# A change to a kernel

A Trainium2 kernel in raw Bass. Each change is traced through the code before it is run; then its result is given, and at the end why.

## The inputs

From the reference program:

~~~python
D_MODEL = 1024
BATCH = 1
SEQ = 512
DEPTH = 1
GRID_W = 64
CTX_LEN = 256
N_MIXERS = 4
EPS = 1e-6
N_MOD = 6
FNET_GROUPS = 4
FNET_GROUP_DIM = D_MODEL // FNET_GROUPS
NA_HEADS = 16
NA_HEAD_DIM = D_MODEL // NA_HEADS
NA_WIN_ROWS = 8
NA_WIN_COLS = 16
SG_CHUNK = 128
SG_GROUPS = 4
SG_DIM = D_MODEL
SG_GROUP_DIM = SG_DIM // SG_GROUPS
ATT_HEADS = 16
ATT_KV_HEADS = 4
ATT_GROUP = ATT_HEADS // ATT_KV_HEADS
ATT_HEAD_DIM = D_MODEL // ATT_HEADS
ATT_Q_BLOCK = 128
ROPE_THETA = 10000.0
FFN_DIM = 2816
FFN_CONV = 3
CONV_WIDTH = D_MODEL
CONV_K = 3
RET_HEADS = 4
RET_QK_DIM = D_MODEL // RET_HEADS
RET_V_DIM = 2 * RET_QK_DIM
RET_QK = RET_HEADS * RET_QK_DIM
RET_V = RET_HEADS * RET_V_DIM
CHUNK = 128
ROPE_BASE = 10000.0
D_FF = -(-8 * D_MODEL // (3 * 256)) * 256
IN_SIZES = (CONV_WIDTH, CONV_WIDTH, CONV_WIDTH, RET_QK, RET_QK, RET_V, RET_V, D_MODEL, D_MODEL)
N_IN = sum(IN_SIZES)
_drawn_inputs = setup_inputs
def setup_inputs(seed=0):
    out = dict(first_inputs(seed))
    for name, value in second_inputs(seed + 1).items():
        if name != "x":
            out[name + "_2"] = value
    return out
def setup_inputs(seed=0):
    import zlib
    import numpy as np
    out = dict(_drawn_inputs(seed))
    spreads = {}
    factors = {'b_mod': 3.503,
     'g_norm_mix': 8.0,
     'g_norm_ffn': 6.199,
     'b_ffn_conv': 21.598,
     'g_ret_2': 3.775}
    for name, (base, spread) in spreads.items():
        noise = np.random.default_rng([zlib.crc32(name.encode()), seed]).standard_normal(out[name].shape)
        drawn = base * np.exp(spread * noise) if base else spread * noise
        out[name] = jnp.asarray(drawn.astype(out[name].dtype))
    for name, factor in factors.items():
        out[name] = (out[name] * factor).astype(out[name].dtype)
    return out
~~~

## The kernel

This version passes the check below. Parts that the changes do not touch are left out, as marked.

~~~python
from contextlib import ExitStack
import numpy as np
import concourse.bass as bass
from concourse import mybir
P = 128
D = 1024
T = 512
KT = D // P
TT = T // P
FF = 2816
FT = FF // P
GROUP = 256
HEADS, QK, V = 4, 256, 512
QT, VT = QK // P, V // P
EPS = 1e-6
PANEL = 8 * P
RAW, SPLIT = 4, 2
MOD_STEPS = 2
MOD_LOADS = KT // MOD_STEPS
MOD_AFTER = {2: 2, 4: 3, 7: 4}
PAIR = 2
OUT_POOL = 5
QUAD = 4
DOWN = FT // 2
REL = T + (TT - 1) * P
FNET = 0
UP = [FNET + KT, 0]
DN = [UP[0] + PAIR * FT, 0]
MIX = DN[0] + 2 * DOWN
GATE = MIX + 3 * KT
HEAD0 = GATE + 2 * KT
HEAD1 = HEAD0 + 2 * QT + VT + KT + VT
HEADP = 2 * QT + VT + VT + VT
ROUT = HEAD1 + (HEADS - 1) * HEADP
WO = ROUT + VT
UP[1] = WO + KT
DN[1] = UP[1] + PAIR * FT
PANELS = DN[1] + 2 * DOWN
ADDED = np.cumsum([0, KT - 2, KT - 1, KT - 1, KT - 2]).tolist()
XC, GB, GC, WQ, WK, WV, GSW, GA, GR = np.cumsum([0, D, D, D, D, D, 2 * D, 2 * D, D]).tolist()
VECTORS = [("c", KT), ("b_mod", 6 * KT), ("g_norm_mix", KT),
           ("g_norm_ffn", KT), ("g_final", KT),
# ... lines 43 to 48 left out
COLS = _n
EARLY = AT["g_norm_ffn"]
S_XR, S_DFT, S_DFTD, S_U = 0, 8, 12, 14
S_CONV, S_RET, S_MERGE, S_Q, S_K, S_V, S_S = 0, 0, 4, 8, 10, 12, 16
# ... lines 53 to 63 left out
    made = {"dft_tokens": dft_tokens, "dft_features": dft_features, "rope": rope, "relative": relative}
    return {n: np.ascontiguousarray(v.astype(np.float32)) for n, v in made.items()}
def build(nc, t, out):
    F32, F32R = mybir.dt.float32, mybir.dt.float32r
    ALU, ACT = mybir.AluOpType, mybir.ActivationFunctionType
    MUL, ADD, SUB = ALU.mult, ALU.add, ALU.subtract
    ds = bass.ds
    ctx = ExitStack()
    with ctx:
        def sb(name, shape, dt=F32):
            return ctx.enter_context(nc.sbuf_tensor(name, shape, dt))
        def sem(name):
            return ctx.enter_context(nc.semaphore(name))
        res = sb("res", [P, KT, T])
        act_hi, act_lo = sb("act_hi", [P, KT, T], F32R), sb("act_lo", [P, KT, T], F32R)
        wide_hi, wide_lo = sb("wide_hi", [P, FT, T], F32R), sb("wide_lo", [P, FT, T], F32R)
        gates = sb("gates", [P, 2 * KT, T])
        raw = sb("raw", [P, RAW, PANEL])
        w_hi, w_lo = sb("w_hi", [P, SPLIT, PANEL], F32R), sb("w_lo", [P, SPLIT, PANEL], F32R)
        tmp = sb("tmp", [P, 7, T])
# ... lines 84 to 87 left out
        mod = sb("mod", [P, 6 * KT])
        gain_ffn, gain_12 = sb("gain_ffn", [P, KT]), sb("gain_12", [P, KT])
        small = sb("small", [P, 8, TT])
        eps, eps_squared, zero = sb("eps", [P, 1]), sb("eps_squared", [P, 1]), sb("zero", [P, 1])
        ones = sb("ones", [P, P])
        eps_ones = sb("eps_ones", [P, P])
        ps = ctx.enter_context(nc.psum_tensor("ps", [P, 8, T], F32))
# ... lines 95 to 104 left out
        def col(name, i=0):
            return cols[:, ds(i + AT[name] - EARLY, 1)]
        def early_cols(name, i, n):
            return early[:, AT[name] + i:AT[name] + i + n]
        def late_cols(name, n):
            return cols[:, AT[name] - EARLY:AT[name] - EARLY + n]
        def u_tile(m):
            return tmp[:, 0, :] if m == 0 else ps[:, m % 7, :]
        def f32(ap):
            return ap.bitcast(F32)
# ... lines 115 to 137 left out
        hi_made, split_done, panel_used = sem("hi_made"), sem("split_done"), sem("panel_used")
# ... lines 139 to 145 left out
        res_scaled, keys_done, key_scale_made = sem("res_scaled"), sem("keys_done"), sem("key_scale_made")
        u_done, u0_copied, u_hi_made, u_made = sem("u_done"), sem("u0_copied"), sem("u_hi_made"), sem("u_made")
        f_ready, f_done, f_q_copied, f_made, f_hi_made = sem("f_ready"), sem("f_done"), sem("f_q_copied"), sem("f_made"), sem("f_hi_made")
        act_ready = sem("act_ready")
        fnet_done, fnet_free = sem("fnet_done"), sem("fnet_free")
        res_squared, squares_added = sem("res_squared"), sem("squares_added")
        norm_summed, norm_std, norm_rstd = sem("norm_summed"), sem("norm_std"), sem("norm_rstd")
        normed, norm_hi_made = sem("normed"), sem("norm_hi_made")
        up_done, conv_step, silu_made, prod_made, prod_hi_made, wide_ready = (
            [sem(f"{n}{f}") for f in range(2)]
            for n in ("up_done", "conv_step", "silu_made", "prod_made", "prod_hi_made", "wide_ready"))
        dn_done, dn_free = [sem("dn_done0"), sem("dn_done1")], [sem("dn_free0"), sem("dn_free1")]
        mix_done, mix_step, mix_free, mix_hi_made, mix_ready = (
            sem(n) for n in ("mix_done", "mix_step", "mix_free", "mix_hi_made", "mix_ready"))
# ... lines 160 to 169 left out
            sem(n) for n in ("gsw_done", "gsw_scaled", "gsw_silu", "o_gated", "ret_made", "ret_hi_made", "ret_ready"))
        merge_hi_made, merge_ready = sem("merge_hi_made"), sem("merge_ready")
        wo_done, wo_free = sem("wo_done"), sem("wo_free")
        out_gained, out_made, out_made_pool, out_stored = (sem(n) for n in ("out_gained", "out_made", "out_made_pool", "out_stored"))
        block = ctx.enter_context(nc.Block())
        @block.sync
        def _(sp):
# ... lines 177 to 181 left out
            def panel(p, slot, src, blocks, first=False):
                if not first:
                    sp.wait_ge(split_done, p - RAW + 1)
                dst = raw[:, slot, :].rearrange("p (k n) -> p k n", k=blocks)
                sp.dma_start(dst, src).then_inc(raw_loaded[slot], 16)
            def mod_chunk(c):
                for k in range(0, KT, MOD_STEPS):
                    at = mod_place(c, k)
                    if at is None:
                        sp.wait_ge(xr_made, TT)
                        sp.wait_ge(xr_hi_made, TT)
                    before = [(b, j) for b in range(c) for j in range(KT) if at is not None and mod_place(b, j) == at]
                    if before:
                        b, j = before[-1]
                        sp.wait_ge(mod_step, b * KT + j + MOD_STEPS)
                    sp.dma_start(mod_weights(c, k, MOD_STEPS), view(t["w_mod"], KT)[:, k:k + MOD_STEPS, c * D:(c + 1) * D]
                                 ).then_inc(mod_loaded(c, k)[0], 16)
# ... lines 199 to 295 left out
            for m in range(KT):
                panel(WO + m, (WO + m) % RAW, w_o[:, :, m * P:(m + 1) * P], KT)
            ffn_panels(1, t["w_ff_down_2"])
            made = {m: (out_made, m + 1) if m < OUT_POOL else (out_made_pool, m - OUT_POOL + 1) for m in range(KT)}
            for m in (0, 1, 5, 2, 3, 6, 4, 7):
                sp.wait_ge(*made[m])
                sp.dma_start(out[m * P:(m + 1) * P, :], gates[:, m, :]).then_inc(out_stored, 16)
            sp.wait_ge(out_stored, 16 * KT)
        @block.gpsimd
        def _(pool):
            nc.gpsimd.memset(ones[:, :], 1.0).then_inc(consts_set, 1)
            nc.gpsimd.memset(zero[:, :], 0.0).then_inc(consts_set, 1)
            nc.gpsimd.memset(eps[:, :], EPS).then_inc(consts_set, 1)
# ... lines 309 to 334 left out
            with pool.Fori(1, PANELS // RAW) as i:
                for u in range(RAW):
                    split(i * RAW + u, u, u % SPLIT, i * 16 + 16)
            for m in range(OUT_POOL, KT):
                pool.wait_ge(out_gained, m + 1)
                pool.wait_ge(norm_rstd, 4)
                nc.gpsimd.tensor_tensor(gates[:, m, :], gates[:, m, :], tmp[:, 2, :], MUL).then_inc(out_made_pool, 1)
        @block.tensor
        def _(pe):
            mm = nc.tensor.matmul
            def product(o, w, wl, a, al, start, stop, opens=False):
                ins = mm(o, w, a, start=start, stop=False)
                if opens:
                    ins.then_inc(panel_used, 1)
                mm(o, wl, a, start=False, stop=False)
                return mm(o, w, al, start=False, stop=stop)
            def w_block(two, b, n=P):
                return w_hi[:, two, b * n:(b + 1) * n], w_lo[:, two, b * n:(b + 1) * n]
            def tile(o, p, two, a_hi, a_lo, ready=None, k=KT, part=0, parts=1):
                if part == 0:
                    pe.wait_ge(split_done, p + 1)
                for b in range(k):
                    if ready:
                        pe.wait_ge(ready[0], ready[1] + b + 1)
                    ins = product(o, *w_block(two, parts * b + part), a_hi[:, b, :], a_lo[:, b, :], b == 0, b == k - 1,
                                  opens=not (isinstance(p, int) and p == 0) and part == 0 and b == 0)
                return ins
            def dft_tokens(tiles):
                for k in range(TT):
                    if tiles[0] == 0:
# ... lines 365 to 390 left out
            for m in range(KT):
# ... lines 392 to 397 left out
                for part, (c0, n) in enumerate(((0, half + 2), (half, half))):
                    for k in range(2):
                        sl = slice(part * GROUP + e * P, part * GROUP + (e + 1) * P)
                        ins = product(ps[:, 1 + 2 * (m % 3) + part, 0:n], wide_hi[:, S_DFTD + k, sl], wide_lo[:, S_DFTD + k, sl],
                                      wide_hi[:, S_U + 2 * g + k, c0:c0 + n], wide_lo[:, S_U + 2 * g + k, c0:c0 + n],
                                      k == 0, k == 1)
                ins.then_inc(f_done, 1)
            pe.wait_ge(f_made, 3 * KT)
            for m in range(KT):
                if m == 7:
                    pe.wait_ge(fnet_free, 1)
                tile(ps[:, m % 7, :], FNET + m, m % 2, act_hi, act_lo, (f_ready, 0) if m == 0 else None
                     ).then_inc(fnet_done, 1)
                if m in MOD_AFTER:
                    mod_sums(MOD_AFTER[m])
            def norm(n, banks):
                pe.wait_ge(squares_added, ADDED[n + 1])
                if len(banks) == 2:
                    mm(ps[:, banks[1], :], ones[:, :], tmp[:, 1, :], start=True, stop=False)
                    mm(ps[:, banks[1], :], eps_ones[:, :], tmp[:, 0, :], start=False, stop=True)
                last = ADDED[n + 1] - ADDED[n] == KT - 1
                ins = mm(ps[:, banks[0], :], ones[:, :], tmp[:, 0, :], start=True, stop=last)
                if not last:
                    pe.wait_ge(res_squared, (n + 1) * KT)
                    ins = mm(ps[:, banks[0], :], ones[:, :], tmp[:, 1, :], start=False, stop=True)
                ins.then_inc(norm_summed, 1)
            def ffn_up(f, act_base):
                def pair(j, u, first=False):
                    if not first:
                        pe.wait_ge(prod_made[f], j - 1)
                    for s in range(PAIR):
                        tile(ps[:, 2 * u + s, :], j * PAIR + UP[f] + s, s, act_hi, act_lo,
                             (act_ready, act_base) if first and u + s == 0 else None).then_inc(up_done[f], 1)
                        if f == 1 and first and u + s == 0:
                            norm(2, [4])
                for j in range(2):
                    pair(j, j, first=True)
                with pe.Fori(1, FT // 2) as i:
                    for u in range(2):
                        pair(i * 2 + u, u)
            def down_panel(f, q, k, two, p, order, start=False, stop=False, a0=None):
                pe.wait_ge(split_done, p + 1)
                if q == 0:
                    pe.wait_ge(wide_ready[f], k * 2 + 2)
                for n, (o, c) in enumerate(order):
                    a_hi, a_lo = (w[:, k * 2 + c, :] for w in (wide_hi, wide_lo))
                    ins = product(ps[:, 4 * q + o, :], *w_block(two, c * QUAD + o), a_hi, a_lo, start and c == 0, stop and c == 1,
                                  opens=n == 0)
                    if stop and c == 1:
                        ins.then_inc(dn_done[f], 1)
            def ffn_down(f):
                pe.wait_ge(prod_made[f], FT)
                by_c = [(o, c) for c in range(2) for o in range(QUAD)]
                by_o = [(o, c) for o in range(QUAD) for c in range(2)]
                for q in range(2):
                    p = DN[f] + q * DOWN
                    if f == 0 and q == 1:
                        mod_sums(5)
                        pe.wait_ge(mod_read, 4)
                    down_panel(f, q, 0, p % 2, p, by_c, start=True)
                    with pe.Fori(0, (DOWN - 3) // 2) as i:
                        for u in range(2):
                            down_panel(f, q, i * 2 + u + 1, (p + 1 + u) % 2, i * 2 + p + 1 + u, by_c)
                    down_panel(f, q, DOWN - 2, (p + DOWN - 2) % 2, p + DOWN - 2, by_c)
                    down_panel(f, q, DOWN - 1, (p + DOWN - 1) % 2, p + DOWN - 1, by_o, stop=True)
            norm(0, [4])
            ffn_up(0, 0)
            ffn_down(0)
            def conv_tiles(j, u, first=False):
                if not first:
                    pe.wait_ge(mix_free, j - 1)
                for s in range(3):
                    tile(ps[:, (3 + 3 * u + s) % 8, :], j * 3 + MIX + s, (u + s) % 2, act_hi, act_lo,
                         (act_ready, KT) if first and u + s == 0 else None).then_inc(mix_done, 1)
                    if first and u == 0 and s == 1:
                        norm(1, [1, 2])
            pe.wait_ge(dn_free[0], QUAD)
# ... lines 475 to 571 left out
            for m in range(KT):
                if m >= 4:
                    pe.wait_ge(wo_free, m - 3)
                tile(ps[:, 4 + m % 4, :], WO + m, m % 2, wide_hi[:, S_MERGE:S_MERGE + KT, :], wide_lo[:, S_MERGE:S_MERGE + KT, :],
                     (merge_ready, 0) if m == 0 else None).then_inc(wo_done, 1)
            ffn_up(1, 2 * KT)
            ffn_down(1)
            norm(3, [0])
        @block.scalar
        def _(act):
            do = nc.scalar.activation
            def hi_of(dst, src, made, **how):
                do(dst, src, ACT.Identity, **how).then_inc(made, 1)
# ... lines 585 to 627 left out
            do(lgt[:, 1, :], lgt[:, 0, :], ACT.Exp, scale=-1.0).then_inc(lg_exp, 1)
            def load_sqrt():
                do(small[:, 6, 0:1], eps[:, :], ACT.Sqrt)
            def square(n, m):
                if m >= 2:
                    act.wait_ge(squares_added, ADDED[n] + m - 1)
                do(tmp[:, 0 if m == 0 else 1, :], res[:, m, :], ACT.Square).then_inc(res_squared, 1)
            def square_both(m):
                if m >= 3:
                    act.wait_ge(squares_added, ADDED[1] + m - 2)
                s = 0 if m == 0 else 2 if m % 2 else 5
                do(tmp[:, s + 1, :], res[:, m, :], ACT.Square, scale=col("g_final", m))
                do(tmp[:, s, :], res[:, m, :], ACT.Square).then_inc(res_squared, 1)
            def gained_hi(m, gain):
                hi_of(act_hi[:, m, :], res[:, m, :], norm_hi_made, scale=gain)
            def std(n, dst, bank):
                act.wait_ge(norm_summed, n + 1)
                do(dst, ps[:, bank, :], ACT.Sqrt, scale=1.0 / D, bias=eps[:, :]).then_inc(norm_std, 1)
            def ffn_gate(f):
                def pair(j, u):
                    act.wait_ge(conv_step[f], j * 3 + 3 if f == 0 else j * 2 + 1)
                    do(tmp[:, 1, :], tmp[:, 0, :], ACT.Silu).then_inc(silu_made[f], 1)
                    act.wait_ge(prod_made[f], j + 1)
                    do(wide_hi[:, j, :], tmp[:, 2, :], ACT.Identity
                       ).then_inc(prod_hi_made[f], 1)
                with act.Fori(0, FT // 2) as i:
                    for u in range(2):
                        pair(i * 2 + u, u)
            load_sqrt()
            for m in range(KT):
                act.wait_ge(fnet_free, m + 1)
                square(0, m)
            std(0, tmp[:, 2, :], 4)
            for k in range(KT):
                act.wait_ge(normed, k + 1)
                hi_of(act_hi[:, k, :], tmp[:, 5 + k % 2, :], norm_hi_made, bias=mod[:, 3 * KT + k:3 * KT + k + 1])
            ffn_gate(0)
            load_sqrt()
            for m in range(KT):
                act.wait_ge(dn_free[0], m + 1)
                gained_hi(m, gain_12[:, m:m + 1])
                if m < QUAD:
                    square_both(m)
            for m in range(QUAD, KT):
                square_both(m)
            act.wait_ge(norm_summed, 2)
            do(tmp[:, 4, :], ps[:, 2, :], ACT.Sqrt, scale=1.0 / D, bias=eps_squared[:, :]).then_inc(norm_std, 1)
            std(1, tmp[:, 6, :], 1)
            with act.Fori(0, KT // 2) as i:
                for u in range(2):
# ... lines 678 to 730 left out
            load_sqrt()
            for m in range(KT):
                act.wait_ge(wo_free, m + 1)
                gained_hi(m, col("g_ffn_2", m))
                square(2, m)
            std(2, tmp[:, 4, :], 4)
            ffn_gate(1)
            load_sqrt()
            for m in range(KT):
                act.wait_ge(dn_free[1], m + 1)
                square(3, m)
                if m:
                    do(gates[:, m - 1, :], res[:, m - 1, :], ACT.Identity, scale=col("g_final_2", m - 1)).then_inc(out_gained, 1)
            std(3, tmp[:, 2, :], 0)
            do(gates[:, KT - 1, :], res[:, KT - 1, :], ACT.Identity, scale=col("g_final_2", KT - 1)).then_inc(out_gained, 1)
        @block.vector
        def _(dve):
            tt, ts, stt = nc.vector.tensor_tensor, nc.vector.tensor_scalar, nc.vector.scalar_tensor_tensor
            links = [0]
            def link(ins):
                links[0] += 1
                ins.then_inc(chain, 1)
                dve.wait_ge(chain, links[0])
            def lo_of(dst, src, hi, made, ready, n):
                dve.wait_ge(made, n)
                tt(dst, src, f32(hi), SUB).then_inc(ready, 1)
# ... lines 757 to 772 left out
            def mod_chunk(c):
                if c == 2:
                    dve.wait_ge(mod_summed, 1)
                acc = mod_acc(c)
                for k in range(KT):
                    w = mod_weights(c, k)[:, 0, 0:D]
                    if k % MOD_STEPS == 0:
                        dve.wait_ge(*mod_loaded(c, k))
                    if k == 0:
                        ts(acc, w, silu_c[:, 0:1], None, MUL).then_inc(mod_step, 1)
                    else:
                        dve.wait_ge(mod_step, KT * c + k)
                        stt(out=acc, in0=w, scalar=silu_c[:, k:k + 1], in1=acc, op0=MUL, op1=ADD).then_inc(mod_step, 1)
            def mod_columns(c0, c1):
                s = slice(c0 * KT, c1 * KT)
                b = early_cols("b_mod", c0 * KT, (c1 - c0) * KT)
                dve.wait_ge(mod_summed, c1)
                tt(mod[:, s], ps[:, 7, s], b, ADD).then_inc(mod_read, 1)
                dve.wait_ge(mod_read, {2: 1, 3: 2, 5: 3, 6: 4}[c1])
# ... lines 792 to 825 left out
            mod_columns(2, 3)
            dve.wait_ge(cols_loaded, 16)
            link(tt(gain_12[:, :], late_cols("g_final", KT), late_cols("g_mix_2", KT), MUL))
            def add_squares(n, m, both=False):
                if m:
                    s = 1 if not both else 2 if m % 2 else 5
                    dve.wait_ge(res_squared, n * KT + m + 1)
                    if both:
                        tt(tmp[:, 1, :], tmp[:, 1, :], tmp[:, s + 1, :], ADD)
                    tt(tmp[:, 0, :], tmp[:, 0, :], tmp[:, s, :], ADD).then_inc(squares_added, 1)
                    dve.wait_ge(squares_added, ADDED[n] + m)
            def gained_lo(n, m, gain):
                dve.wait_ge(norm_hi_made, n * KT + m + 1)
                stt(out=act_lo[:, m, :], in0=res[:, m, :], scalar=gain, in1=f32(act_hi[:, m, :]), op0=MUL, op1=SUB
                    ).then_inc(act_ready, 1)
            def rstd(n, std, stds):
                dve.wait_ge(norm_std, stds)
                nc.vector.reciprocal(std, std).then_inc(norm_rstd, 1)
                dve.wait_ge(norm_rstd, n + 1)
            dve.wait_ge(xt_loaded, 16)
            for m in range(KT):
                dve.wait_ge(fnet_done, m + 1)
                stt(out=res[:, m, :], in0=ps[:, m % 7, :], scalar=mod[:, 2 * KT + m:2 * KT + m + 1], in1=res[:, m, :],
                    op0=MUL, op1=ADD).then_inc(fnet_free, 1)
                if m:
                    add_squares(0, m - 1)
                if m == 2:
                    mod_chunk(4)
            mod_columns(3, 5)
            link(stt(out=gain_ffn[:, :], in0=mod[:, 4 * KT:5 * KT], scalar=1.0,
                     in1=late_cols("g_norm_ffn", KT), op0=ADD, op1=MUL))
            def ffn_product(f):
                def pair(j, u):
                    dve.wait_ge(up_done[f], j * 2 + 1)
                    g, value = ps[:, 2 * u, :], ps[:, 2 * u + 1, :]
                    if f == 0:
# ... lines 862 to 880 left out
                with dve.Fori(0, FT // 2) as i:
                    for u in range(2):
                        pair(i * 2 + u, u)
            rstd(0, tmp[:, 2, :], 1)
            for k in range(KT + 1):
                if k < KT:
                    if k >= 2:
                        dve.wait_ge(act_ready, k - 1)
                    stt(out=tmp[:, 5 + k % 2, :], in0=res[:, k, :], scalar=gain_ffn[:, k:k + 1], in1=tmp[:, 2, :],
                        op0=MUL, op1=MUL).then_inc(normed, 1)
                if k:
                    dve.wait_ge(norm_hi_made, k)
                    stt(out=act_lo[:, k - 1, :], in0=tmp[:, 5 + (k - 1) % 2, :], scalar=mod[:, 3 * KT + k - 1:3 * KT + k],
                        in1=f32(act_hi[:, k - 1, :]), op0=ADD, op1=SUB).then_inc(act_ready, 1)
            ffn_product(0)
            mod_chunk(5)
            mod_columns(5, 6)
# ... lines 898 to 920 left out
            for m in range(QUAD, KT):
                add_squares(1, m, both=True)
            scale, scale_squared = tmp[:, 4, :], tmp[:, 5, :]
            rstd(1, scale, 2)
            link(tt(scale_squared, scale, scale, MUL))
            with dve.Fori(0, KT // 2) as i:
                for u in range(2):
# ... lines 928 to 946 left out
                    hi, lo = (x[:, j + S_CONV, :] for x in (wide_hi, wide_lo))
                    lo_of(lo, tmp[:, 3, :], hi, mix_hi_made, mix_ready, j + 1)
                    dve.wait_ge(mix_ready, j + 1)
            dve.wait_ge(norm_std, 3)
            link(nc.vector.reciprocal(tmp[:, 6, :], tmp[:, 6, :]))
            for k in range(KT):
                stt(out=res[:, k, :], in0=res[:, k, :], scalar=col("g_final", k), in1=tmp[:, 6, :], op0=MUL, op1=MUL
# ... lines 954 to 1074 left out
                tt(res[:, m, :], ps[:, 4 + m % 4, :], res[:, m, :], ADD).then_inc(wo_free, 1)
                gained_lo(2, m, col("g_ffn_2", m))
                add_squares(2, m)
            rstd(2, tmp[:, 4, :], 4)
            ffn_product(1)
            for m in range(KT):
                dve.wait_ge(dn_done[1], m + 1)
                tt(res[:, m, :], ps[:, m, :], res[:, m, :], ADD).then_inc(dn_free[1], 1)
                if m:
                    add_squares(3, m - 1)
            rstd(3, tmp[:, 2, :], 5)
            for m in range(OUT_POOL):
                dve.wait_ge(out_gained, m + 1)
                tt(gates[:, m, :], gates[:, m, :], tmp[:, 2, :], MUL).then_inc(out_made, 1)
def kernel(**inputs):
    from concourse import bacc
    from concourse.bass_utils import run_bass_kernel_spmd
# ... lines 1092 to 1103 left out
    t = {n: nc.dram_tensor(f"in_{n}", v.shape, F32, kind="ExternalInput").ap() for n, v in arrays.items()}
    out = nc.dram_tensor("out", (D, T), F32, kind="ExternalOutput").ap()
# ... lines 1106 to 1109 left out
~~~

## The check

Each version is built for the chip and then run in the instruction-level simulator with its race detector on. The run must end, and the outputs must be finite and agree with the reference within bounds. A version can fail by a data race, a semaphore race, a deadlock, NaN or inf, wrong values, a read of memory that it has not written, or a refusal by the build. The simulator fills memory that was never written with NaN and refuses most reads of bytes that still belong to an earlier tile. The race detector takes semaphore waits and drains, with what follows from them, as order. Queue order serves between TensorE's matmuls and transposes, except in the row-tile case below; on another engine it does not order a compute instruction's write after an earlier compute instruction's read, whatever the distance. It also counts as data races, when nothing orders them, two engines on one PSUM bank and 32-partition quadrant, reads included; two matmuls from different row tiles of one tiling mode into one bank and quadrant; and two Pool instructions in which different Q7 cores both read or both write the same 16 partitions, the cores being counted from each operand's start partition. A wait on an engine's compute instruction covers its earlier compute instructions. Most reads of SBUF or PSUM bytes last written under another tensor's name are refused, padding included.

## Change 1, to the kernel above

~~~diff
--- before.py
+++ after.py
@@ -17,7 +17,7 @@
 RAW, SPLIT = 4, 2
 MOD_STEPS = 2
 MOD_LOADS = KT // MOD_STEPS
-MOD_AFTER = {2: 2, 4: 3, 7: 4}
+MOD_AFTER = {2: 2, 4: 3, 6: 4}
 PAIR = 2
 OUT_POOL = 5
 QUAD = 4
@@ -36,7 +36,7 @@
 UP[1] = WO + KT
 DN[1] = UP[1] + PAIR * FT
 PANELS = DN[1] + 2 * DOWN
-ADDED = np.cumsum([0, KT - 2, KT - 1, KT - 1, KT - 2]).tolist()
+HALF = T // 2
 XC, GB, GC, WQ, WK, WV, GSW, GA, GR = np.cumsum([0, D, D, D, D, D, 2 * D, 2 * D, D]).tolist()
 VECTORS = [("c", KT), ("b_mod", 6 * KT), ("g_norm_mix", KT),
            ("g_norm_ffn", KT), ("g_final", KT),
@@ -146,11 +146,12 @@
         res_scaled, keys_done, key_scale_made = sem("res_scaled"), sem("keys_done"), sem("key_scale_made")
         u_done, u0_copied, u_hi_made, u_made = sem("u_done"), sem("u0_copied"), sem("u_hi_made"), sem("u_made")
         f_ready, f_done, f_q_copied, f_made, f_hi_made = sem("f_ready"), sem("f_done"), sem("f_q_copied"), sem("f_made"), sem("f_hi_made")
-        act_ready = sem("act_ready")
         fnet_done, fnet_free = sem("fnet_done"), sem("fnet_free")
-        res_squared, squares_added = sem("res_squared"), sem("squares_added")
-        norm_summed, norm_std, norm_rstd = sem("norm_summed"), sem("norm_std"), sem("norm_rstd")
-        normed, norm_hi_made = sem("normed"), sem("norm_hi_made")
+        res_squared, squares_added, norm_summed, norm_std, norm_rstd = (
+            [sem(f"{n}{i}") for i in range(4)]
+            for n in ("res_squared", "squares_added", "norm_summed", "norm_std", "norm_rstd"))
+        normed, norm_hi_made, act_ready = sem("normed"), *(
+            [sem(f"{n}{i}") for i in range(3)] for n in ("norm_hi_made", "act_ready"))
         up_done, conv_step, silu_made, prod_made, prod_hi_made, wide_ready = (
             [sem(f"{n}{f}") for f in range(2)]
             for n in ("up_done", "conv_step", "silu_made", "prod_made", "prod_hi_made", "wide_ready"))
@@ -170,7 +171,9 @@
             sem(n) for n in ("gsw_done", "gsw_scaled", "gsw_silu", "o_gated", "ret_made", "ret_hi_made", "ret_ready"))
         merge_hi_made, merge_ready = sem("merge_hi_made"), sem("merge_ready")
         wo_done, wo_free = sem("wo_done"), sem("wo_free")
-        out_gained, out_made, out_made_pool, out_stored = (sem(n) for n in ("out_gained", "out_made", "out_made_pool", "out_stored"))
+        out_gained, out_made, out_made_pool = (
+            [sem(f"{n}{i}") for i in range(2)] for n in ("out_gained", "out_made", "out_made_pool"))
+        out_stored = sem("out_stored")
         block = ctx.enter_context(nc.Block())
         @block.sync
         def _(sp):
@@ -296,11 +299,15 @@
             for m in range(KT):
                 panel(WO + m, (WO + m) % RAW, w_o[:, :, m * P:(m + 1) * P], KT)
             ffn_panels(1, t["w_ff_down_2"])
-            made = {m: (out_made, m + 1) if m < OUT_POOL else (out_made_pool, m - OUT_POOL + 1) for m in range(KT)}
-            for m in (0, 1, 5, 2, 3, 6, 4, 7):
-                sp.wait_ge(*made[m])
-                sp.dma_start(out[m * P:(m + 1) * P, :], gates[:, m, :]).then_inc(out_stored, 16)
-            sp.wait_ge(out_stored, 16 * KT)
+            for i in range(2):
+                t_ = slice(i * HALF, (i + 1) * HALF)
+                for m in (0, 1, 5, 2, 3, 6, 4, 7):
+                    if m < OUT_POOL:
+                        sp.wait_ge(out_made[i], m + 1)
+                    else:
+                        sp.wait_ge(out_made_pool[i], m - OUT_POOL + 1)
+                    sp.dma_start(out[m * P:(m + 1) * P, t_], gates[:, m, t_]).then_inc(out_stored, 16)
+            sp.wait_ge(out_stored, 16 * 2 * KT)
         @block.gpsimd
         def _(pool):
             nc.gpsimd.memset(ones[:, :], 1.0).then_inc(consts_set, 1)
@@ -335,10 +342,12 @@
             with pool.Fori(1, PANELS // RAW) as i:
                 for u in range(RAW):
                     split(i * RAW + u, u, u % SPLIT, i * 16 + 16)
-            for m in range(OUT_POOL, KT):
-                pool.wait_ge(out_gained, m + 1)
-                pool.wait_ge(norm_rstd, 4)
-                nc.gpsimd.tensor_tensor(gates[:, m, :], gates[:, m, :], tmp[:, 2, :], MUL).then_inc(out_made_pool, 1)
+            for i in range(2):
+                t_ = slice(i * HALF, (i + 1) * HALF)
+                for m in range(OUT_POOL, KT):
+                    pool.wait_ge(out_gained[i], m + 1)
+                    pool.wait_ge(norm_rstd[3], i + 1)
+                    nc.gpsimd.tensor_tensor(gates[:, m, t_], gates[:, m, t_], tmp[:, 2, t_], MUL).then_inc(out_made_pool[i], 1)
         @block.tensor
         def _(pe):
             mm = nc.tensor.matmul
@@ -350,14 +359,14 @@
                 return mm(o, w, al, start=False, stop=stop)
             def w_block(two, b, n=P):
                 return w_hi[:, two, b * n:(b + 1) * n], w_lo[:, two, b * n:(b + 1) * n]
-            def tile(o, p, two, a_hi, a_lo, ready=None, k=KT, part=0, parts=1):
+            def tile(o, p, two, a_hi, a_lo, ready=None, k=KT, part=0, parts=1, again=False):
                 if part == 0:
                     pe.wait_ge(split_done, p + 1)
                 for b in range(k):
                     if ready:
                         pe.wait_ge(ready[0], ready[1] + b + 1)
                     ins = product(o, *w_block(two, parts * b + part), a_hi[:, b, :], a_lo[:, b, :], b == 0, b == k - 1,
-                                  opens=not (isinstance(p, int) and p == 0) and part == 0 and b == 0)
+                                  opens=not (isinstance(p, int) and p == 0) and part == 0 and b == 0 and not again)
                 return ins
             def dft_tokens(tiles):
                 for k in range(TT):
@@ -402,36 +411,49 @@
                                       wide_hi[:, S_U + 2 * g + k, c0:c0 + n], wide_lo[:, S_U + 2 * g + k, c0:c0 + n],
                                       k == 0, k == 1)
                 ins.then_inc(f_done, 1)
-            pe.wait_ge(f_made, 3 * KT)
-            for m in range(KT):
-                if m == 7:
-                    pe.wait_ge(fnet_free, 1)
-                tile(ps[:, m % 7, :], FNET + m, m % 2, act_hi, act_lo, (f_ready, 0) if m == 0 else None
-                     ).then_inc(fnet_done, 1)
+            for m in range(KT - 1):
+                if m == 1:
+                    pe.wait_ge(f_made, 3 * KT)
+                tile(ps[:, m, :], FNET + m, m % 2, act_hi, act_lo, (f_ready, 0) if m == 0 else None).then_inc(fnet_done, 1)
                 if m in MOD_AFTER:
                     mod_sums(MOD_AFTER[m])
-            def norm(n, banks):
-                pe.wait_ge(squares_added, ADDED[n + 1])
+            pe.wait_ge(fnet_free, 2)
+            halves = [slice(i * HALF, (i + 1) * HALF) for i in range(2)]
+            m = KT - 1
+            for i, t_ in enumerate(halves):
+                tile(ps[:, i, t_], FNET + m, m % 2, act_hi[:, :, t_], act_lo[:, :, t_], again=i > 0).then_inc(fnet_done, 1)
+                if i == 0:
+                    pe.wait_ge(squares_added[0], KT - 2)
+                    for b, s in enumerate(halves):
+                        mm(ps[:, 4 + b, s], ones[:, :], tmp[:, 0, s], start=True, stop=False)
+            for i, t_ in enumerate(halves):
+                pe.wait_ge(res_squared[0], KT + i)
+                mm(ps[:, 4 + i, t_], ones[:, :], tmp[:, 1, t_], start=False, stop=True).then_inc(norm_summed[0], 1)
+            def norm(n, banks, tokens=slice(0, T), added=KT - 1):
+                pe.wait_ge(squares_added[n], added)
                 if len(banks) == 2:
-                    mm(ps[:, banks[1], :], ones[:, :], tmp[:, 1, :], start=True, stop=False)
-                    mm(ps[:, banks[1], :], eps_ones[:, :], tmp[:, 0, :], start=False, stop=True)
-                last = ADDED[n + 1] - ADDED[n] == KT - 1
-                ins = mm(ps[:, banks[0], :], ones[:, :], tmp[:, 0, :], start=True, stop=last)
-                if not last:
-                    pe.wait_ge(res_squared, (n + 1) * KT)
-                    ins = mm(ps[:, banks[0], :], ones[:, :], tmp[:, 1, :], start=False, stop=True)
-                ins.then_inc(norm_summed, 1)
-            def ffn_up(f, act_base):
-                def pair(j, u, first=False):
-                    if not first:
+                    mm(ps[:, banks[1], tokens], ones[:, :], tmp[:, 1, tokens], start=True, stop=False)
+                    mm(ps[:, banks[1], tokens], eps_ones[:, :], tmp[:, 0, tokens], start=False, stop=True)
+                mm(ps[:, banks[0], tokens], ones[:, :], tmp[:, 0, tokens], start=True, stop=True).then_inc(norm_summed[n], 1)
+            def ffn_up(f):
+                def pair(j, u):
+                    if not isinstance(j, int):
                         pe.wait_ge(prod_made[f], j - 1)
                     for s in range(PAIR):
                         tile(ps[:, 2 * u + s, :], j * PAIR + UP[f] + s, s, act_hi, act_lo,
-                             (act_ready, act_base) if first and u + s == 0 else None).then_inc(up_done[f], 1)
-                        if f == 1 and first and u + s == 0:
+                             (act_ready[2], 0) if f == 1 and isinstance(j, int) and j + s == 0 else None).then_inc(up_done[f], 1)
+                        if f == 1 and isinstance(j, int) and j + s == 0:
                             norm(2, [4])
-                for j in range(2):
-                    pair(j, j, first=True)
+                if f == 0:
+                    for i, t_ in enumerate(halves):
+                        for s in range(PAIR):
+                            ins = tile(ps[:, s, t_], UP[0] + s, s, act_hi[:, :, t_], act_lo[:, :, t_],
+                                       (act_ready[0], i * KT) if s == 0 else None, again=s != i)
+                            if i:
+                                ins.then_inc(up_done[0], 1)
+                else:
+                    pair(0, 0)
+                pair(1, 1)
                 with pe.Fori(1, FT // 2) as i:
                     for u in range(2):
                         pair(i * 2 + u, u)
@@ -445,6 +467,27 @@
                                   opens=n == 0)
                     if stop and c == 1:
                         ins.then_inc(dn_done[f], 1)
+            def down_end(p0):
+                pe.wait_ge(dn_free[1], QUAD)
+                pe.wait_ge(split_done, p0 + 1)
+                tiles = range(QUAD)
+                order = ([(0, 0, o) for o in tiles] + [(1, 0, o) for o in tiles[:2]] + [(0, 1, o) for o in tiles] +
+                         [(1, 0, o) for o in tiles[2:]] + [(1, 1, o) for o in tiles])
+                for i, last, o in order:
+                    t_ = halves[i]
+                    if (i, last, o) == (0, 1, 0):
+                        pe.wait_ge(split_done, p0 + 2)
+                    for c in range(2):
+                        k = 2 * (DOWN - 2 + last) + c
+                        ins = product(ps[:, 4 * (1 - i) + o, t_], *w_block((p0 + last) % 2, c * QUAD + o),
+                                      wide_hi[:, k, t_], wide_lo[:, k, t_], i == 1 and last == 0 and c == 0, last == 1 and c == 1,
+                                      opens=i == 0 and o == 0 and c == 0)
+                    if last:
+                        ins.then_inc(dn_done[1], 1)
+                    if (i, last, o) == (1, 1, 2):
+                        pe.wait_ge(dn_free[1], KT)
+                        norm(3, [4], halves[0], added=2 * QUAD - 1)
+                norm(3, [5], halves[1], added=2 * QUAD - 1 + QUAD)
             def ffn_down(f):
                 pe.wait_ge(prod_made[f], FT)
                 by_c = [(o, c) for c in range(2) for o in range(QUAD)]
@@ -458,17 +501,19 @@
                     with pe.Fori(0, (DOWN - 3) // 2) as i:
                         for u in range(2):
                             down_panel(f, q, i * 2 + u + 1, (p + 1 + u) % 2, i * 2 + p + 1 + u, by_c)
+                    if f == 1 and q == 1:
+                        down_end(p + DOWN - 2)
+                        continue
                     down_panel(f, q, DOWN - 2, (p + DOWN - 2) % 2, p + DOWN - 2, by_c)
                     down_panel(f, q, DOWN - 1, (p + DOWN - 1) % 2, p + DOWN - 1, by_o, stop=True)
-            norm(0, [4])
-            ffn_up(0, 0)
+            ffn_up(0)
             ffn_down(0)
             def conv_tiles(j, u, first=False):
                 if not first:
                     pe.wait_ge(mix_free, j - 1)
                 for s in range(3):
                     tile(ps[:, (3 + 3 * u + s) % 8, :], j * 3 + MIX + s, (u + s) % 2, act_hi, act_lo,
-                         (act_ready, KT) if first and u + s == 0 else None).then_inc(mix_done, 1)
+                         (act_ready[1], 0) if first and u + s == 0 else None).then_inc(mix_done, 1)
                     if first and u == 0 and s == 1:
                         norm(1, [1, 2])
             pe.wait_ge(dn_free[0], QUAD)
@@ -574,9 +619,8 @@
                     pe.wait_ge(wo_free, m - 3)
                 tile(ps[:, 4 + m % 4, :], WO + m, m % 2, wide_hi[:, S_MERGE:S_MERGE + KT, :], wide_lo[:, S_MERGE:S_MERGE + KT, :],
                      (merge_ready, 0) if m == 0 else None).then_inc(wo_done, 1)
-            ffn_up(1, 2 * KT)
+            ffn_up(1)
             ffn_down(1)
-            norm(3, [0])
         @block.scalar
         def _(act):
             do = nc.scalar.activation
@@ -628,21 +672,23 @@
             do(lgt[:, 1, :], lgt[:, 0, :], ACT.Exp, scale=-1.0).then_inc(lg_exp, 1)
             def load_sqrt():
                 do(small[:, 6, 0:1], eps[:, :], ACT.Sqrt)
-            def square(n, m):
-                if m >= 2:
-                    act.wait_ge(squares_added, ADDED[n] + m - 1)
-                do(tmp[:, 0 if m == 0 else 1, :], res[:, m, :], ACT.Square).then_inc(res_squared, 1)
+            halves = [slice(i * HALF, (i + 1) * HALF) for i in range(2)]
+            def square(n, m, tokens=slice(0, T), before=None):
+                before = m - 1 if before is None else before
+                if before > 0:
+                    act.wait_ge(squares_added[n], before)
+                do(tmp[:, 0 if m == 0 else 1, tokens], res[:, m, tokens], ACT.Square).then_inc(res_squared[n], 1)
             def square_both(m):
                 if m >= 3:
-                    act.wait_ge(squares_added, ADDED[1] + m - 2)
+                    act.wait_ge(squares_added[1], m - 2)
                 s = 0 if m == 0 else 2 if m % 2 else 5
                 do(tmp[:, s + 1, :], res[:, m, :], ACT.Square, scale=col("g_final", m))
-                do(tmp[:, s, :], res[:, m, :], ACT.Square).then_inc(res_squared, 1)
-            def gained_hi(m, gain):
-                hi_of(act_hi[:, m, :], res[:, m, :], norm_hi_made, scale=gain)
-            def std(n, dst, bank):
-                act.wait_ge(norm_summed, n + 1)
-                do(dst, ps[:, bank, :], ACT.Sqrt, scale=1.0 / D, bias=eps[:, :]).then_inc(norm_std, 1)
+                do(tmp[:, s, :], res[:, m, :], ACT.Square).then_inc(res_squared[1], 1)
+            def gained_hi(n, m, gain):
+                hi_of(act_hi[:, m, :], res[:, m, :], norm_hi_made[n], scale=gain)
+            def std(n, dst, bank, tokens=slice(0, T), count=1):
+                act.wait_ge(norm_summed[n], count)
+                do(dst[:, tokens], ps[:, bank, tokens], ACT.Sqrt, scale=1.0 / D, bias=eps[:, :]).then_inc(norm_std[n], 1)
             def ffn_gate(f):
                 def pair(j, u):
                     act.wait_ge(conv_step[f], j * 3 + 3 if f == 0 else j * 2 + 1)
@@ -654,24 +700,28 @@
                     for u in range(2):
                         pair(i * 2 + u, u)
             load_sqrt()
-            for m in range(KT):
+            for m in range(KT - 1):
                 act.wait_ge(fnet_free, m + 1)
                 square(0, m)
-            std(0, tmp[:, 2, :], 4)
-            for k in range(KT):
-                act.wait_ge(normed, k + 1)
-                hi_of(act_hi[:, k, :], tmp[:, 5 + k % 2, :], norm_hi_made, bias=mod[:, 3 * KT + k:3 * KT + k + 1])
+            for i, t_ in enumerate(halves):
+                act.wait_ge(fnet_free, KT + i)
+                square(0, KT - 1, t_)
+            for i, t_ in enumerate(halves):
+                std(0, tmp[:, 2, :], 4 + i, t_, i + 1)
+                for k in range(KT):
+                    act.wait_ge(normed, i * KT + k + 1)
+                    hi_of(act_hi[:, k, t_], tmp[:, 5 + k % 2, t_], norm_hi_made[0], bias=mod[:, 3 * KT + k:3 * KT + k + 1])
             ffn_gate(0)
             load_sqrt()
             for m in range(KT):
                 act.wait_ge(dn_free[0], m + 1)
-                gained_hi(m, gain_12[:, m:m + 1])
+                gained_hi(1, m, gain_12[:, m:m + 1])
                 if m < QUAD:
                     square_both(m)
             for m in range(QUAD, KT):
                 square_both(m)
-            act.wait_ge(norm_summed, 2)
-            do(tmp[:, 4, :], ps[:, 2, :], ACT.Sqrt, scale=1.0 / D, bias=eps_squared[:, :]).then_inc(norm_std, 1)
+            act.wait_ge(norm_summed[1], 1)
+            do(tmp[:, 4, :], ps[:, 2, :], ACT.Sqrt, scale=1.0 / D, bias=eps_squared[:, :]).then_inc(norm_std[1], 1)
             std(1, tmp[:, 6, :], 1)
             with act.Fori(0, KT // 2) as i:
                 for u in range(2):
@@ -731,18 +781,30 @@
             load_sqrt()
             for m in range(KT):
                 act.wait_ge(wo_free, m + 1)
-                gained_hi(m, col("g_ffn_2", m))
+                gained_hi(2, m, col("g_ffn_2", m))
                 square(2, m)
             std(2, tmp[:, 4, :], 4)
             ffn_gate(1)
             load_sqrt()
+            def out_gain(m, i):
+                do(gates[:, m, halves[i]], res[:, m, halves[i]], ACT.Identity, scale=col("g_final_2", m)).then_inc(out_gained[i], 1)
             for m in range(KT):
                 act.wait_ge(dn_free[1], m + 1)
-                square(3, m)
-                if m:
-                    do(gates[:, m - 1, :], res[:, m - 1, :], ACT.Identity, scale=col("g_final_2", m - 1)).then_inc(out_gained, 1)
-            std(3, tmp[:, 2, :], 0)
-            do(gates[:, KT - 1, :], res[:, KT - 1, :], ACT.Identity, scale=col("g_final_2", KT - 1)).then_inc(out_gained, 1)
+                if m < QUAD:
+                    square(3, m)
+                    out_gain(m, 0)
+                    out_gain(m, 1)
+                else:
+                    square(3, m, halves[0])
+            for m in range(QUAD, KT):
+                act.wait_ge(dn_free[1], m + QUAD + 1)
+                square(3, m, halves[1], before=m + QUAD - 1 if m > QUAD else QUAD - 1)
+                if m == QUAD + 2:
+                    std(3, tmp[:, 2, :], 4, halves[0], 1)
+                out_gain(m, 0)
+            std(3, tmp[:, 2, :], 5, halves[1], 2)
+            for m in range(QUAD, KT):
+                out_gain(m, 1)
         @block.vector
         def _(dve):
             tt, ts, stt = nc.vector.tensor_tensor, nc.vector.tensor_scalar, nc.vector.scalar_tensor_tensor
@@ -826,34 +888,40 @@
             mod_columns(2, 3)
             dve.wait_ge(cols_loaded, 16)
             link(tt(gain_12[:, :], late_cols("g_final", KT), late_cols("g_mix_2", KT), MUL))
-            def add_squares(n, m, both=False):
+            halves = [slice(i * HALF, (i + 1) * HALF) for i in range(2)]
+            def add_squares(n, m, both=False, tokens=slice(0, T), squared=None, added=None):
                 if m:
                     s = 1 if not both else 2 if m % 2 else 5
-                    dve.wait_ge(res_squared, n * KT + m + 1)
+                    dve.wait_ge(res_squared[n], squared or m + 1)
                     if both:
                         tt(tmp[:, 1, :], tmp[:, 1, :], tmp[:, s + 1, :], ADD)
-                    tt(tmp[:, 0, :], tmp[:, 0, :], tmp[:, s, :], ADD).then_inc(squares_added, 1)
-                    dve.wait_ge(squares_added, ADDED[n] + m)
+                    tt(tmp[:, 0, tokens], tmp[:, 0, tokens], tmp[:, s, tokens], ADD).then_inc(squares_added[n], 1)
+                    dve.wait_ge(squares_added[n], added or m)
             def gained_lo(n, m, gain):
-                dve.wait_ge(norm_hi_made, n * KT + m + 1)
+                dve.wait_ge(norm_hi_made[n], m + 1)
                 stt(out=act_lo[:, m, :], in0=res[:, m, :], scalar=gain, in1=f32(act_hi[:, m, :]), op0=MUL, op1=SUB
-                    ).then_inc(act_ready, 1)
-            def rstd(n, std, stds):
-                dve.wait_ge(norm_std, stds)
-                nc.vector.reciprocal(std, std).then_inc(norm_rstd, 1)
-                dve.wait_ge(norm_rstd, n + 1)
+                    ).then_inc(act_ready[n], 1)
+            def rstd(n, std, count=1, tokens=slice(0, T)):
+                dve.wait_ge(norm_std[n], count)
+                nc.vector.reciprocal(std[:, tokens], std[:, tokens]).then_inc(norm_rstd[n], 1)
+                dve.wait_ge(norm_rstd[n], count)
             dve.wait_ge(xt_loaded, 16)
-            for m in range(KT):
-                dve.wait_ge(fnet_done, m + 1)
-                stt(out=res[:, m, :], in0=ps[:, m % 7, :], scalar=mod[:, 2 * KT + m:2 * KT + m + 1], in1=res[:, m, :],
-                    op0=MUL, op1=ADD).then_inc(fnet_free, 1)
+            def fnet_residual(m, bank, tokens, n):
+                dve.wait_ge(fnet_done, n)
+                stt(out=res[:, m, tokens], in0=ps[:, bank, tokens], scalar=mod[:, 2 * KT + m:2 * KT + m + 1],
+                    in1=res[:, m, tokens], op0=MUL, op1=ADD).then_inc(fnet_free, 1)
+            for m in range(KT - 1):
+                fnet_residual(m, m, slice(0, T), m + 1)
                 if m:
                     add_squares(0, m - 1)
                 if m == 2:
                     mod_chunk(4)
+            add_squares(0, KT - 2)
             mod_columns(3, 5)
             link(stt(out=gain_ffn[:, :], in0=mod[:, 4 * KT:5 * KT], scalar=1.0,
                      in1=late_cols("g_norm_ffn", KT), op0=ADD, op1=MUL))
+            for i, t_ in enumerate(halves):
+                fnet_residual(KT - 1, i, t_, KT + i)
             def ffn_product(f):
                 def pair(j, u):
                     dve.wait_ge(up_done[f], j * 2 + 1)
@@ -881,17 +949,19 @@
                 with dve.Fori(0, FT // 2) as i:
                     for u in range(2):
                         pair(i * 2 + u, u)
-            rstd(0, tmp[:, 2, :], 1)
-            for k in range(KT + 1):
-                if k < KT:
-                    if k >= 2:
-                        dve.wait_ge(act_ready, k - 1)
-                    stt(out=tmp[:, 5 + k % 2, :], in0=res[:, k, :], scalar=gain_ffn[:, k:k + 1], in1=tmp[:, 2, :],
-                        op0=MUL, op1=MUL).then_inc(normed, 1)
-                if k:
-                    dve.wait_ge(norm_hi_made, k)
-                    stt(out=act_lo[:, k - 1, :], in0=tmp[:, 5 + (k - 1) % 2, :], scalar=mod[:, 3 * KT + k - 1:3 * KT + k],
-                        in1=f32(act_hi[:, k - 1, :]), op0=ADD, op1=SUB).then_inc(act_ready, 1)
+            for i, t_ in enumerate(halves):
+                rstd(0, tmp[:, 2, :], i + 1, t_)
+                for k in range(KT + 1):
+                    n = i * KT + k
+                    if k < KT:
+                        if n >= 2:
+                            dve.wait_ge(act_ready[0], n - 1)
+                        stt(out=tmp[:, 5 + k % 2, t_], in0=res[:, k, t_], scalar=gain_ffn[:, k:k + 1], in1=tmp[:, 2, t_],
+                            op0=MUL, op1=MUL).then_inc(normed, 1)
+                    if k:
+                        dve.wait_ge(norm_hi_made[0], n)
+                        stt(out=act_lo[:, k - 1, t_], in0=tmp[:, 5 + (k - 1) % 2, t_], scalar=mod[:, 3 * KT + k - 1:3 * KT + k],
+                            in1=f32(act_hi[:, k - 1, t_]), op0=ADD, op1=SUB).then_inc(act_ready[0], 1)
             ffn_product(0)
             mod_chunk(5)
             mod_columns(5, 6)
@@ -921,7 +991,7 @@
             for m in range(QUAD, KT):
                 add_squares(1, m, both=True)
             scale, scale_squared = tmp[:, 4, :], tmp[:, 5, :]
-            rstd(1, scale, 2)
+            rstd(1, scale)
             link(tt(scale_squared, scale, scale, MUL))
             with dve.Fori(0, KT // 2) as i:
                 for u in range(2):
@@ -947,7 +1017,7 @@
                     hi, lo = (x[:, j + S_CONV, :] for x in (wide_hi, wide_lo))
                     lo_of(lo, tmp[:, 3, :], hi, mix_hi_made, mix_ready, j + 1)
                     dve.wait_ge(mix_ready, j + 1)
-            dve.wait_ge(norm_std, 3)
+            dve.wait_ge(norm_std[1], 2)
             link(nc.vector.reciprocal(tmp[:, 6, :], tmp[:, 6, :]))
             for k in range(KT):
                 stt(out=res[:, k, :], in0=res[:, k, :], scalar=col("g_final", k), in1=tmp[:, 6, :], op0=MUL, op1=MUL
@@ -1075,17 +1145,30 @@
                 tt(res[:, m, :], ps[:, 4 + m % 4, :], res[:, m, :], ADD).then_inc(wo_free, 1)
                 gained_lo(2, m, col("g_ffn_2", m))
                 add_squares(2, m)
-            rstd(2, tmp[:, 4, :], 4)
+            rstd(2, tmp[:, 4, :])
             ffn_product(1)
             for m in range(KT):
                 dve.wait_ge(dn_done[1], m + 1)
                 tt(res[:, m, :], ps[:, m, :], res[:, m, :], ADD).then_inc(dn_free[1], 1)
-                if m:
-                    add_squares(3, m - 1)
-            rstd(3, tmp[:, 2, :], 5)
-            for m in range(OUT_POOL):
-                dve.wait_ge(out_gained, m + 1)
-                tt(gates[:, m, :], gates[:, m, :], tmp[:, 2, :], MUL).then_inc(out_made, 1)
+                if m < QUAD:
+                    add_squares(3, m)
+                else:
+                    add_squares(3, m, tokens=halves[0])
+            def second_half(m):
+                o = m - QUAD
+                dve.wait_ge(dn_done[1], KT + o + 1)
+                tt(res[:, m, halves[1]], ps[:, o, halves[1]], res[:, m, halves[1]], ADD).then_inc(dn_free[1], 1)
+                add_squares(3, m, tokens=halves[1], squared=KT + o + 1, added=KT + o)
+            def result(i):
+                for m in range(OUT_POOL):
+                    dve.wait_ge(out_gained[i], m + 1)
+                    tt(gates[:, m, halves[i]], gates[:, m, halves[i]], tmp[:, 2, halves[i]], MUL).then_inc(out_made[i], 1)
+            for m in range(QUAD, KT):
+                second_half(m)
+            rstd(3, tmp[:, 2, :], 1, halves[0])
+            result(0)
+            rstd(3, tmp[:, 2, :], 2, halves[1])
+            result(1)
 def kernel(**inputs):
     from concourse import bacc
     from concourse.bass_utils import run_bass_kernel_spmd
~~~

### Trace

**Step 1. The hunks.**
- `MOD_AFTER`: `mod_sums(4)` (bank 7) moves from after m=7 to after m=6. `ADDED` is replaced by `HALF`=256.
- Semaphores: norm families become lists of 4, `norm_hi_made`/`act_ready` lists of 3, output ones lists of 2.
- SP and Pool: final stores and products by token halves.
- PE `tile`: `again` suppresses `panel_used`.
- PE fnet: `f_made` wait moves to m=1; tile 7 goes to bank 0 (half 0) and bank 1 (half 1); norm 0 sums go to banks 4 and 5.
- PE `norm`, `ffn_up`: new counts; first pair of f=0 by halves.
- PE `down_end`: last two panels; half 1 goes to banks 0..3; norm 3 to banks 4, 5.
- ACT and DVE: squares, std, rstd, hi/lo and outputs follow the halves.

**Step 2. Is bank 0 free with `f_made` awaited only at m=1?** f products use `1 + 2 * (m % 3) + part`, banks 1..6. Bank 0 last held `u_tile(7)`, which becomes S_U data that the last f products read. Tile 0 waits per block on `f_ready` 1..8. The exact u waits are left out. Banks 1..6 are first rewritten at m=1, behind `f_made` 24. No printed line shows a conflict.

**Step 3. Fnet tile 7.** `fnet_free` ≥ 2 means DVE has read banks 0 and 1. `fnet_done` reaches 7, then 8 and 9; `fnet_residual(KT-1, i, t_, KT + i)` waits 8 and 9. `fnet_free` then gives 8 and 9, which are ACT's waits `KT + i`. After half 0 PE waits `squares_added[0]` ≥ 6. DVE adds m=1..5 in its loop and m=6 by `add_squares(0, KT - 2)`, so 6, before it needs tile 7. There is no cycle. These adds also follow DVE's reads of banks 4 and 5, so the openings there are ordered.

**Step 4. Does a start destroy the norm sums?** Bank 4 half 0 and bank 5 half 1 are opened, then the tile in bank 1 starts. The Trainium skill's PSUM page states that a start clears bits only in its own bank and quadrants. Banks 4 and 5 keep theirs, and `start=False` adds `tmp[:, 1]`. `res_squared[0]` is 7 after m=6, then 8 and 9; PE waits 8 and 9. ACT writes tmp 1 after `squares_added` 6, after its last reader.

**Step 5. `mod_sums(4)` earlier.** DVE's `mod_chunk(4)` runs at m=2 before any wait on m=7. `mod_columns(3, 5)` now precedes residual 7 and waits `mod_summed` 5, issued after m=6. PE needs nothing of residual 7 for it. The inside of `mod_sums` is left out. In these counts no cycle appears.

**Step 6. Norm 0 application.** Could act_hi be overwritten while tile 7 half 1 reads it? ACT's first write needs `norm_summed[0]` ≥ 1, a matmul behind both halves of tile 7; matmuls complete in order. That closes it. DVE: i=0,k=0 n=0 makes `normed` 1; k=2 waits `act_ready[0]` 1 before reusing tmp 5; k=8 waits hi 8. For i=1,k=0 n=8 waits 7 and writes another half; k=1 waits 8; k=8 waits hi 16. ACT waits `normed` 1..16. `std` half 1 needs `norm_summed[0]` 2, already on its way. `norm_std` 1, 2 match rstd counts.

**Step 7. `ffn_up(0)` and the weight ring.** Order: (i0,s0) opens, (i0,s1) `again`=True, (i1,s0) `again`=True, (i1,s1) opens. The second opening comes after the last use of panel s0, so its slot is not released early. Two openings for two panels. Splitting s1 needs only panel s0's opening, so no deadlock. For fnet panel 7, half 0 opens and the next opening is behind half 1. `up_done[0]` rises only in i=1, to 1 then 2; DVE reads bank 0 after both halves. The second start in bank 0 clears bits, not half 0's finished data. Banks 0 and 1 were read by DVE before it makes `act_ready[0]`.

**Step 8. Norms 1 and 2.** `norm(1, [1, 2])` waits 7, increments once; ACT makes `norm_std[1]` 1 and 2, DVE waits 1 and 2. Norm 2: 7 adds, one sum, one std, one rstd. Bank 4's wo tile was read before the 7 adds. In `ffn_up(1)` python ints 0 and 1 skip the `prod_made` wait as before; register j takes it.

**Step 9. `down_end` sums.** Banks 4..7 hold panels 0..8 over all tokens. Half 0 gets panels 9 and 10 there; half 1 of those goes to banks 0..3, with a start at last=0,c=0. Is the split sum joined? DVE adds `ps[:, m, :]` full width for m=4..7, then `ps[:, o, halves[1]]` into the same res. Yes. k is 18..21, as formerly. PE enters after `dn_free[1]` 4, so banks 0..3 have been read. `dn_done[1]` goes 5..8 for half 0 and 9..12 for half 1; DVE waits m+1, then KT+o+1. Bank 4+o is not written after its increment until norm 3, which waits `dn_free[1]` 8.

**Step 10. Is panel p0 released too soon?** Opening p0+1 at (0,1,0) precedes (1,0,2) and (1,0,3), which still read p0's slot. This looks like a race on w_hi. The slot's next user would be p0+2 = DN[1]+22 = `PANELS`, and the Pool loop ends at PANELS-1. Nothing writes there.

**Step 11. Squares of norm 3.** `res_squared[3]`: 4, 8, 12. `squares_added[3]`: 3 after m=3, 7 after half 0, 11 at the end. PE waits 7 and 7+4=11. ACT half 1: m=4 waits 3, since the last reader of tmp 1 half 1 is m=3's add; m=5 waits 8, m=6 9, m=7 10. DVE waits 9..12 squares and 8..11 adds. RAW on res[4] half 1 inside DVE is covered by its intervening `squares_added` wait.

**Step 12. Deadlock around `std` at m=6?** ACT waits `norm_summed[3]` 1, which PE issues after (1,1,2), needing `dn_free` 8 and 7 adds. Neither needs ACT beyond half 0. PE then does (1,1,3); DVE takes 12; ACT squares m=7; PE sums into bank 5. ACT reads bank 4 meanwhile. It ends. DVE, in 0..3, never meets PE's current bank.

**Step 13. Outputs.** `out_gained[0]` reaches 4 in the first loop, 8 in the second; `[1]` 4, then 8. Half 1 of m≥4 is gained after its final residual. tmp 2's halves are separately written, inverted and read; DVE and Pool wait on them. SP waits per half, and 16 stores give 256. Operands stay in SBUF for Pool.

**Step 14. Budget.** 22 semaphores are added against the 256 on the core, of which some are reserved; the full base count is not printed.

**Step 15. Weighing.** No fault survives. The riskiest access is the late read of panel p0's slot in `down_end`, closed by `PANELS = DN[1] + 2 * DOWN`; next is the split half 1 sum, closed by `second_half`. Residual doubt lies in left-out `mod_sums` and u waits. Forecast: the version passes.

Verdict before the run: it passes the check (chance of passing: 88 in 100).

### Result

The version passed the check.

## Why change 1 passed

A near version failed with a data race:

~~~text
RaceCondition: Single-core race (core 0)
READ(w_hi) without proper synchronization with prior op WRITE(w_hi) which is Pool instruction #55, but this READ is only synchronized with Pool instructions through #54.
Prior Instruction I-795 :  PL TensorTensor wait:S[panel_used]>=R[Pool_tmp_781] out=[dt.float32r@w_hi_set:[[2048, 128], [1, 1]]] in=[dt.float32@raw_set+2048:[[4096, 128], [1, 1]], dt.float32@zero_set:[[1, 128], [1, 1]]] op=AluOpType.add 
[cut]
~~~

From that version to this one (the hunks that bear on the fault; one other is left out):

~~~diff
--- before.py
+++ after.py
@@ -449,5 +449,5 @@
                         for s in range(PAIR):
                             ins = tile(ps[:, s, t_], UP[0] + s, s, act_hi[:, :, t_], act_lo[:, :, t_],
-                                       (act_ready[0], i * KT) if s == 0 else None, again=i > 0)
+                                       (act_ready[0], i * KT) if s == 0 else None, again=s != i)
                             if i:
                                 ins.then_inc(up_done[0], 1)
~~~

The first up pair of `ffn_up(0)` runs each weight panel twice, once per token half, so the place most easily broken is the release of the first panel's slot. Pool may overwrite a two-deep slot once the next panel's opening product has raised `panel_used`. By the code that opening means the older panel's reads are over.

With `again=s != i`, panel 8 opens at i=0,s=0. The product (0,1) and the reread (1,0) raise nothing, and panel 9 opens at (1,1), behind the last read of panel 8. TensorE matmuls complete in program order, so the release is true. Still two increments serve two panels.

The near version had `again=i > 0`. Panel 9 opened at (0,1), before (1,0) read panel 8's slot again, so Pool could already write panel 10 there. Its message fits: a Pool TensorTensor waiting on `panel_used`, with output at the start of `w_hi` and input at `raw_set+2048`, which is raw slot 2. Panel 10 has raw slot 10 % 4 = 2 and split slot 0. The message does not name the reading matmul; it is likely one of (1,0).

The other hunk between the two versions is not printed. In the version that passed, the early opening in `down_end` frees nothing that is reused: no panel follows p0+1, since p0+2 equals `PANELS`.

On a chip. No chip run of this version is shown, and a pass in the simulator leaves that open.

The trace in hindsight. The forecast was right. Step 7 decided it: it placed the second opening "after the last use of panel s0", which is exactly what the near version lacked. Recounted: openings at (0,0) and (1,1); p0+2 = 260 = `PANELS`, a multiple of 4; `dn_done[1]` 5 to 12; `squares_added[3]` 3, 7, 11; 22 more semaphores; 16 stores that bring `out_stored` to 256. Step 15 ranked the `down_end` slot read as riskiest, while the near run failed in what fits step 7's place. Steps 2 and 5 rested partly on left-out u waits and `mod_sums`, and step 14 on an unprinted base count; the pass settles these for the check only.

To carry over. When a tile is split into passes that reread a weight panel, check that the increment which frees that panel's slot is issued after the last pass reading it, and that each panel still raises the count once.
